# A change to a kernel

A Trainium2 kernel in raw Bass. Each change is traced through the code before it is run; then its result is given, and at the end why.

## The inputs

From the reference program:

~~~python
D_MODEL = 1024
BATCH = 1
SEQ = 2048
DEPTH = 1
DEC_BATCH = 1
DEC_SEQ = 64
PAST_LEN = 128
CHUNK = 64
MIX_WIDTH = D_MODEL
ATTN_WIDTH = MIX_WIDTH // 2
POOL_WIDTH = MIX_WIDTH - ATTN_WIDTH
HEAD_DIM = 64
N_HEADS = ATTN_WIDTH // HEAD_DIM
POOL_WINDOWS = (2, 4, 8, 16)
N_POOL_GROUPS = len(POOL_WINDOWS)
POOL_GROUP = POOL_WIDTH // N_POOL_GROUPS
POOL_HIST = max(POOL_WINDOWS) - 1
Q_BLOCK = 128
EPS = 1e-6
IN_COLS = 4 * ATTN_WIDTH + N_HEADS + 2 * POOL_WIDTH
kernel_name = "fox_pool_hybrid_stream_step"
_drawn_inputs = setup_inputs
def setup_inputs(seed: int = 0) -> dict:
    key = jax.random.key(seed)
    ks = jax.random.split(key, 20)
    f32 = jnp.float32
    D = D_MODEL
    nrm = lambda k, s: jax.random.normal(k, s, f32)
    return {
        "x_prompt": nrm(ks[0], (BATCH, SEQ, D)),
        "x_sample": nrm(ks[1], (DEC_BATCH, DEC_SEQ, D)),
        "c_prompt": nrm(ks[2], (BATCH, D)),
        "c_sample": nrm(ks[3], (DEC_BATCH, D)),
        "cache_k": nrm(ks[4], (DEPTH, DEC_BATCH, PAST_LEN, N_HEADS, HEAD_DIM)),
        "cache_v": nrm(ks[5], (DEPTH, DEC_BATCH, PAST_LEN, N_HEADS, HEAD_DIM)),
        "cache_logf": jax.nn.log_sigmoid(nrm(ks[6], (DEPTH, DEC_BATCH, PAST_LEN, N_HEADS)) + 2.0),
        "state_pool": nrm(ks[7], (DEPTH, DEC_BATCH, POOL_HIST, POOL_WIDTH)),
        "norm_g": 1.0 + 0.05 * nrm(ks[8], (DEPTH, D)),
        "w_ada": 0.3 * D ** -0.5 * nrm(ks[9], (DEPTH, D, 3 * D)),
        "b_ada": 0.02 * nrm(ks[10], (DEPTH, 3 * D)),
        "w_in": D ** -0.5 * nrm(ks[11], (DEPTH, D, IN_COLS)),
        "b_f": 0.1 * nrm(ks[12], (DEPTH, N_HEADS)),
        "w_pool": POOL_GROUP ** -0.5 * nrm(ks[13], (DEPTH, N_POOL_GROUPS, POOL_GROUP, POOL_GROUP)),
        "pool_scale": 1.0 + 0.1 * nrm(ks[14], (DEPTH, POOL_WIDTH)),
        "w_out": MIX_WIDTH ** -0.5 * nrm(ks[15], (DEPTH, MIX_WIDTH, D)),
        "final_g": 1.0 + 0.05 * nrm(ks[16], (D,)),
    }
def setup_inputs(seed=0):
    import zlib
    import numpy as np
    out = dict(_drawn_inputs(seed))
    spreads = {}
    factors = {'cache_k': 8.0, 'cache_v': 8.0, 'cache_logf': 8.0, 'state_pool': 8.0, 'pool_scale': 7.873}
    for name, (base, spread) in spreads.items():
        noise = np.random.default_rng([zlib.crc32(name.encode()), seed]).standard_normal(out[name].shape)
        drawn = base * np.exp(spread * noise) if base else spread * noise
        out[name] = __import__('jax').numpy.asarray(drawn.astype(out[name].dtype))
    for name, factor in factors.items():
        out[name] = (out[name] * factor).astype(out[name].dtype)
    return out
~~~

## The kernel

This version passes the check below. Parts that the changes do not touch are left out, as marked.

~~~python
from contextlib import ExitStack
import concourse.bass as bass
from concourse import mybir
F32 = mybir.dt.float32
F32R = mybir.dt.float32r
BF16 = mybir.dt.bfloat16
ALU = mybir.AluOpType
ACT = mybir.ActivationFunctionType
AX = mybir.AxisListType.X
P = 128
D = 1024
KT = D // P
# ... lines 13 to 18 stand in the diff
GROUPS = 4
WINDOWS = (2, 4, 8, 16)
HIST = 15
A = 512
T = SEQ + DEC
TC = T + PAST
# ... lines 25 to 31 stand in the diff
COL_U = COL_F + HEADS
COL_PG = COL_U + A
ROW_CP, ROW_CS, ROW_G, ROW_B, ROW_PS, NROWS = 0, 8, 16, 24, 48, 52
class Scope(ExitStack):
    def __init__(self, nc, tag):
        super().__init__()
        self.nc, self.tag = nc, tag
    def sb(self, name, shape, dt=F32):
        return self.enter_context(self.nc.sbuf_tensor(f"{self.tag}_{name}", shape, dt))
    def ps(self, name, shape, dt=F32):
        return self.enter_context(self.nc.psum_tensor(f"{self.tag}_{name}", shape, dt))
    def sem(self, name):
        return self.enter_context(self.nc.semaphore(f"{self.tag}_{name}"))
def raw(x):
    return x.bitcast(F32)
class Tile:
    def __init__(self, n, kind, g):
        self.n, self.kind, self.g = n, kind, g
        base = {"K": COL_K, "Q": COL_Q, "U": COL_U, "PG": COL_PG, "AG": COL_AG}[kind]
# ... lines 51 to 55 left out
        self.c0, self.n = CHUNKS[c]
class Use:
    def __init__(self, j, slots):
        self.j, self.slot, self.turn = j, j % slots, j // slots
# ... lines 60 to 63 left out
NT = NQ + 1
PARTS = [(p * 512, 512) for p in range(4)] + [(SEQ, DEC)]
NP = len(PARTS)
U_DEC = HIST + SEQ
U_ALL = U_DEC + HIST + DEC
VC = A + HEADS
ACC_RING, M_RING, F_RING, ROW_RING, HL_RING, D_RING = 5, 3, 2, 2, 2, 2
# ... lines 71 to 103 left out
M_USES = uses(lambda kind, x: kind in ("cache", "state", "f_sum", "f_turn", "k_rows", "mix", "tails"), M_RING)
# ... lines 105 to 125 left out
ROW_USES = {key: Use(j, ROW_RING) for key, j in ROW_EV.items()}
# ... lines 127 to 131 left out
def load_qk(sp, dram, bufs, h, landed, which=range(QK_PARTS)):
    pair, e = divmod(h, 2)
    lo, hi, top = e * DH, (e + 1) * DH, DH + 4
    q, k = dram["q"], dram["k"]
    qa, qb, ka, kb = bufs
# ... lines 137 to 142 left out
        dst, src = parts[n]
        sp.dma_start(raw(dst), src).then_inc(landed, 16)
def stage_project(nc, io, keep, dram):
    ODD = [1.0 / n for n in (15, 13, 11, 9, 7, 5, 3)]
    NM = NT * HEADS
    HALF = A // 2
    V_HALF = ((0, HALF + HEADS), (HALF + HEADS, VC))
    GATE_AT = 3
    with Scope(nc, "prj") as s:
# ... lines 152 to 156 left out
        st = s.sb("st", [P, 6, NT])
# ... lines 158 to 167 left out
        wphi, wplo, u, gsc, sa, sb_ = (keep[n] for n in ("wphi", "wplo", "u", "gsc", "sa", "sb"))
        dhi, dlo, of = keep["dhi"], keep["dlo"], keep["of"]
        lx, cum, fs, fhi, fr = (keep[n] for n in ("lx", "cum", "fs", "fhi", "fr"))
        with Scope(nc, "val") as a:
# ... lines 172 to 178 stand in the diff
            wraw = b.sb("wraw", [P, KT, P])
            whi, wlo = [None] * 2, [None] * 2
            for n in range(2):
                whi[n] = b.sb(f"whi{n}", [P, KT, P], F32R)
                wlo[n] = b.sb(f"wlo{n}", [P, KT, P], F32R)
            row = [b.sb(f"row{n}", [P, 512]) for n in range(ROW_RING)]
# ... lines 185 to 196 left out
        (rows_in, const, turned, cols_ok, silu_ok, m_full, m_row, m_col, ab, g_in, gb_in,
         g_full, g_ok, g_out, small_in, w_hi, w_lo, sq, var, rs, nr, xn_ok, xturn, hf_ok,
         hi_ok, lo_ok, v_full, vf_ok, vhi_ok, vlo_ok, cv_in) = (s.sem(n) for n in names)
        ada_in = [s.sem(f"ada_in{k}") for k in range(KT)]
        vw_in = [s.sem(f"vw_in{k}") for k in range(2)]
        x_in = [s.sem(f"x_in{n}") for n in range(2)]
# ... lines 203 to 212 stand in the diff
        hl_out = [s.sem(f"hl_out{n}") for n in range(HL_RING)]
        cols, ident = keep["cols"], keep["ident"]
        rows = ah[0:NROWS, KT - 1, 528:528 + P]
        slab = al[:, :, 0:2 * D]
        graw = ah[:, :, D:2 * D]
        vraw = ah[:, :, D - VC:D]
        QUAD = [slice(32 * n, 32 * n + 2) for n in range(4)]
# ... lines 220 to 222 left out
        pair = sc[:, :].rearrange("p (w k) -> p k w", w=2)
        win = io["w_in"][0].rearrange("(k p) n -> p k n", p=P)
        wada = io["w_ada"][0].rearrange("(k p) n -> p k n", p=P)
        GATE_SLOT = (GATE_AT + 2) % 2
# ... lines 227 to 305 left out
        def _(sp):
# ... lines 307 to 340 left out
            for kind, x in PROJECT_EVENTS:
# ... lines 342 to 392 left out
                elif kind == "tails":
                    use = ROW_USES["tails", x]
                    m_wait(sp, m_free, ("tails", x), 1)
                    dst = io["pool_prompt"][0, 0] if x == 0 else io["pool_sample"][0, 0]
# ... lines 397 to 399 left out
            sp.wait_ge(f_out, 16 * 22)
            for n in range(2):
                sp.wait_ge(hl_out[n], 32 * sum(1 for v in HL_USES.values() if v.slot == n))
                sp.wait_ge(row_out[n], 16 * sum(row_dmas(k) for k, v in ROW_USES.items() if v.slot == n))
# ... lines 404 to 420 stand in the diff
                    pool.memset(early[:, g, t:t + 1], w / min(t + 1, w)).then_inc(early_ok, 1)
            for t in range(NT):
                n = rows_of(t)
# ... lines 424 to 429 stand in the diff
                                   ALU.subtract).then_inc(wt_lo, 1)
        @block.tensor
        def _(pe):
            def turn(t):
# ... lines 434 to 441 left out
                for k in range(KT):
                    mm = pe.transpose(xps[b][:, k * P:k * P + n], xn[t % 2][0:n, k * P:(k + 1) * P], ident[0:n, 0:n])
                mm.then_inc(xturn, 1)
            def gate():
                pe.wait_ge(g_in, 64)
                pe.wait_ge(hf_ok, KT * (GATE_AT + 1))
                for k in range(KT):
                    for n in range(4):
                        cs = slice(n * 256, (n + 1) * 256)
                        mm = pe.matmul(xps[GATE_SLOT][QUAD[n], cs], pair[:, k, :], graw[:, k, cs],
                                       start=(k == 0), stop=(k == KT - 1))
                mm.then_inc(g_full, 1)
            def value(t):
# ... lines 455 to 459 left out
                for h, w, split in ((hhi, vhi_w, w_hi), (hhi, vlo_w, w_lo), (hlo, vhi_w, w_lo)):
                    if h is hlo:
                        pe.wait_ge(lo_ok, t + 1)
                    for k in range(KT):
                        if t == 0:
                            pe.wait_ge(split, k + 1 if h is hhi else KT)
                        for half, (a0, a1) in enumerate(V_HALF):
                            mm = pe.matmul(vps[t % 2][0:n, half, 0:a1 - a0], h[:, k, ts], w[:, k, a0:a1],
# ... lines 468 to 474 stand in the diff
                pe.wait_ge(ada_in[k], 16)
                for n in range(4):
                    mm = pe.matmul(ada[n][QUAD[n], :], pair[:, k, :], slab[:, k, n * 512:(n + 1) * 512],
# ... lines 478 to 482 left out
            for n in range(2 * KT):
                q = n // 4
                mm = pe.transpose(ada[q][:, n % 4 * 2:n % 4 * 2 + 2], mrow[q][:, n % 4 * P:(n % 4 + 1) * P], ident[QUAD[q], QUAD[q]])
# ... lines 486 to 608 left out
            def weights(n):
                act.wait_ge(wt_in, 16 * (n + 1))
                if n >= 2:
                    act.wait_ge(full, NCH * (n - 1))
                act.activation(whi[n % 2][:, :, :], wraw[:, :, :], ACT.Copy).then_inc(wt_hi, 1)
# ... lines 614 to 919 left out
        self.index, self.head, self.groups = index, head, groups
        self.rows = slice(4 * groups[0], 4 * groups[-1] + 4)
        self.pair, self.e = divmod(head, 2)
# ... lines 923 to 925 left out
        self.step, self.row, self.m, self.q0 = step, row, m, q0
        self.w0, self.k0, self.n, self.b = w0, k0, n, b
        self.mask0, self.last = mask0, last
class Piece:
    def __init__(self, step, c, row, m, part, w0, n):
        self.step, self.c, self.row, self.m, self.part, self.w0, self.n = step, c, row, m, part, w0, n
class Unit:
    def __init__(self, step, out, c, tile, w0, keys, q0, width, skip):
        self.step, self.out, self.c, self.tile, self.w0, self.keys = step, out, c, tile, w0, keys
        self.q0, self.width, self.skip, self.n = q0, width, skip, width - skip
        self.dec = tile >= NQ
        self.first = self.last = False
class Out:
    def __init__(self, step, q0, width):
        self.step, self.q0, self.width, self.cols = step, q0, width, slice(q0, q0 + width)
NR = NQ + 1
PIECE = 1024
STEP_GROUPS = ((0, 1), (2,), (3,))
NG = len(STEP_GROUPS)
STEPS = [Step(NG * h + n, h, groups) for h in range(HEADS) for n, groups in enumerate(STEP_GROUPS)]
BLOCKS, PIECES, UNITS, OUTS = [], [], [], []
# ... lines 947 to 957 left out
        for row in range(4 * c + 3, 4 * c - 1, -1):
# ... lines 959 to 976 left out
        u.first = n == 0 or st.units[n - 1].out is not u.out
        u.last = n == len(st.units) - 1 or st.units[n + 1].out is not u.out
        if u.last:
            u.out.last_unit = u
for _st in STEPS:
    plan(_st)
class Slice:
    def __init__(self, k):
# ... lines 985 to 1018 stand in the diff
            return max(at("value", x.last_unit.i), at("add", x.i - O_RING))
        if kind == "low":
            return at("high", x.i)
        if kind == "add":
# ... lines 1023 to 1037 stand in the diff
            return 275 + 83 * x.n // 100, 170
        if kind in ("w_high", "w_low"):
            return (930 if kind == "w_high" else 1130), 150
# ... lines 1041 to 1046 stand in the diff
        for _ in range(todo):
            best = None
            for (engine, kind), table in tables.items():
# ... lines 1050 to 1069 stand in the diff
    with Scope(nc, "att") as s:
        o_raw, o_lo = keep["o_raw"], keep["o_lo"]
        with Scope(nc, "ohi") as a:
            o_hi = a.sb("w", [P, KT, D], F32R)
        qk = [keep["qk"], (s.sb("qa1", [P, T], F32R), s.sb("qb1", [KQ, T], F32R),
                           s.sb("ka1", [P, TC], F32R), s.sb("kb1", [KQ, TC], F32R))]
        qa, qb, ka, kb = ([x[n] for x in qk] for n in range(4))
        with Scope(nc, "gat") as a:
            gate = a.sb("gate", [P, 2, D])
            st_ = a.sb("st", [P, 6, NT])
# ... lines 1080 to 1082 left out
        with Scope(nc, "zin") as a:
# ... lines 1084 to 1087 left out
            y = a.sb("y", [P, 2, D])
            o = a.sb("o", [P, 2, D])
            fg = a.sb("fg", [P, D])
            junk = a.sb("junk", [P, D], BF16)
# ... lines 1092 to 1102 stand in the diff
        ag = [s.sb(f"ag{n}", [P, 512]) for n in range(2)]
        zhi = [s.sb(f"zhi{n}", [P, 512], F32R) for n in range(2)]
        zlo = [s.sb(f"zlo{n}", [P, 512], F32R) for n in range(2)]
        sps = [s.ps(f"sps{n}", [P, 512]) for n in range(S_RING)]
        tps = [s.ps(f"tps{n}", [P, 512]) for n in range(T_RING)]
        ops = [s.ps(f"ops{n}", [P, 512]) for n in range(O_RING)]
# ... lines 1109 to 1125 stand in the diff
        full_h = (full0, full1)
        acc = [[sps[0], sps[1]], [tps[0], tps[1]]]
        W = [P] * NQ + [DEC]
        TOKENS = [0, 1, NQ] + list(range(2, NQ))
# ... lines 1130 to 1136 left out
        def weights(st, row, w0, n):
            at = {0: 512 * row, 1: 4 * 512 + (row % 4) * 1024, 2: (row % 4) * 1536, 3: (row % 4) * 2048, 4: 4 * 512 + 4 * 1024}[row // 4]
            at += ARENA - SIZES[st.index % NG] if st.index % 2 else 0
            return wts[0:DEC if row == NQ else P, at + w0:at + w0 + n]
        def rows_done(st):
            return sum(sum(b.last for b in x.blocks) for x in STEPS[:st.index + 1])
        def gates(out):
            return NS * out.step.pair + out.i % NS
# ... lines 1145 to 1158 left out
        def rec_out(sp, st):
            sp.wait_ge(rect_ok, st.index + 1)
            h, e, r, first = st.head, st.e, st.rows, 0 in st.groups
            at = rec_at(P * r.start)
# ... lines 1163 to 1172 stand in the diff
                    sp.wait_ge(g_lo, n - 1)
                sp.dma_start(ag[n % 2][:, 0:out.width], dram["ag"][st.pair, :, out.cols]).then_inc(rb_in[n % 2], 16)
                for e in range(2):
                    sp.dma_start(rb[n % 2][halves(e)[0], 0:out.width],
                                 dram["rden"][2 * st.pair + e, rec_at(out.q0):rec_at(out.q0) + out.width].partition_broadcast(DH)).then_inc(rb_in[n % 2], 16)
                if n >= 1:
                    gate_out(sp, n - 1)
# ... lines 1180 to 1184 left out
        def z_gate(t):
            order = [out.q0 for out in OUTS if out.step.pair == PAIRS - 1 and out.step.e == 1]
            return LAST + order.index(SEQ if t == NQ else 512 * (t // 4))
        def load_token(sp, i):
            t = TOKENS[i]
            b, n, c0, g = i % 2, W[t], t * P, z_gate(t)
# ... lines 1191 to 1200 left out
        def _(sp):
# ... lines 1202 to 1207 left out
            load_v(sp, 1)
            for st in STEPS:
                if st is STEPS[-1]:
                    sp.wait_ge(t_full, STEPS[-2].units[-1].i + 1)
# ... lines 1212 to 1217 stand in the diff
                    load_qk(sp, dram, qk[st.e], st.head + 2, qk_in[st.e])
                elif at == NG - 1 and st.head + 2 == HEADS:
                    sp.wait_ge(s_full, st.blocks[-1].i + 1)
                    for n in range(2):
                        k = slice(n * KT // 2, (n + 1) * KT // 2)
                        sp.dma_start(o_raw[:, k, :], wv[:, k, :]).then_inc(w_in, 16)
                elif at == 0 and st.head >= 1:
                    sp.wait_ge(val_ok, STEPS[st.index - 1].units[-1].i + 1)
                    if st.head < HEADS - 1:
                        load_v(sp, st.head + 1)
# ... lines 1228 to 1234 stand in the diff
            for i in range(2, len(TOKENS)):
                load_token(sp, i)
                if i == 3:
                    gate_out(sp, NS * PAIRS - 1)
            for n in range(2):
                sp.wait_ge(z_out[n], 32 * (NS * PAIRS // 2))
# ... lines 1241 to 1244 left out
        def _(pe):
            for kind, x in ORDER["PE"]:
                st = x.step
                h, e = st.head, st.e
                if kind == "score":
                    if x is BLOCKS[0]:
                        pe.wait_ge(keep["qk0_in"], QK)
                    elif h >= 1 and x is STEPS[NG * h].blocks[0]:
                        pe.wait_ge(qk_in[e], QK * (h // 2 + e))
                    if x.i >= S_RING:
                        pe.wait_ge(s_free, x.i - S_RING + 1)
# ... lines 1256 to 1271 stand in the diff
                    else:
                        for t in range(x.skip // P, 4):
                            mm = pe.transpose(bank[:, t * P:(t + 1) * P], weights(st, 4 * x.c + t, x.w0, P),
                                              keep["ident"][:, :])
                    mm.then_inc(t_full, 1)
                elif kind == "value":
                    if h == 0 and x.i in FIRST_UNITS:
                        c = FIRST_UNITS.index(x.i)
                        pe.wait_ge(v0_in[c], 16 * (3 if c == 0 else 1))
                    elif h >= 1 and x is STEPS[NG * h].units[0]:
# ... lines 1282 to 1288 stand in the diff
                        mm = pe.matmul(bank[:, x.skip:x.width], vt[e][0:x.keys, x.tile, :],
                                       part[b][0:x.keys, x.skip:x.width],
# ... lines 1291 to 1297 stand in the diff
                if i >= 2:
# ... lines 1299 to 1306 stand in the diff
                            out = acc[b][m][0:n, :]
                            pe.matmul(out, zh[b][:, k, 0:n], o_hi[:, k, cols], start=(k == 0), stop=False)
                            pe.matmul(out, zh[b][:, k, 0:n], o_lo[:, k, cols], start=False, stop=False)
                            mm = pe.matmul(out, zl[b][:, k, 0:n], o_hi[:, k, cols], start=False, stop=(k == KT - 1))
                        else:
                            pe.matmul(acc[b][m][:, :], zh[b][:, k, :], o_hi[:, k, cols], start=(k == 0), stop=False)
                            mm = pe.matmul(acc[b][m][:, :], zh[b][:, k, :], o_lo[:, k, cols], start=False, stop=(k == KT - 1))
# ... lines 1314 to 1316 left out
        def _(act):
            for kind, x in ORDER["ACT"]:
# ... lines 1319 to 1325 left out
                if kind == "exp":
                    act.wait_ge(row_ok, rows_done(st) - sum(b.last for b in st.blocks) + 1
                                + [b.row for b in st.blocks if b.last].index(x.row))
                    if x.i == st.pieces[0].i and st.index >= 2 * NG:
                        act.wait_ge(rec_ok, st.index - 2 * NG + 1)
# ... lines 1331 to 1336 stand in the diff
                        act.wait_ge(val_ok, x.i - W_RING + 1)
                    act.activation(whi[x.i % W_RING][0:x.keys, x.skip:x.width], tps[x.i % T_RING][0:x.keys, x.skip:x.width],
                                   ACT.Copy).then_inc(hi_ok, 1)
                elif kind == "out":
                    b = x.i % O_RING
                    main, low = halves(e)
# ... lines 1343 to 1379 left out
        def _(dve):
            for kind, x in ORDER["DVE"]:
                if kind == "w_low":
                    dve.wait_ge(w_hi, x.i + 1)
                    dve.tensor_tensor(o_lo[:, x.i, :], o_raw[:, x.i, :], raw(o_hi[:, x.i, :]), ALU.subtract).then_inc(w_lo, 1)
                    continue
                st = x.step if kind != "den" else x
                e = st.e
                if kind == "score":
# ... lines 1389 to 1398 stand in the diff
                elif kind == "low":
                    b = x.i % W_RING
                    dve.wait_ge(hi_ok, x.i + 1)
                    dve.tensor_tensor(wlo[b][0:x.keys, x.skip:x.width], tps[x.i % T_RING][0:x.keys, x.skip:x.width],
                                      raw(whi[b][0:x.keys, x.skip:x.width]), ALU.subtract).then_inc(lo_ok, 1)
                elif kind == "add":
# ... lines 1405 to 1407 left out
                    if st.pair >= 1:
                        dve.wait_ge(g_lo, gates(x) - NS + 1)
                    dve.tensor_tensor(att[main, x.cols], ops[b][main, 0:x.width], tmp[main, b, 0:x.width],
                                      ALU.add).then_inc(out_ok, 1)
# ... lines 1412 to 1430 stand in the diff
                which = 0 if t < NQ else 1
                r = [st_[0:n, j, i:i + 1] for j in range(6)]
                def residual(m):
                    cols = slice(m * 512, (m + 1) * 512)
# ... lines 1435 to 1439 left out
                for m in range(2):
                    cols = slice(m * 512, (m + 1) * 512)
# ... lines 1442 to 1477 left out
                if i < LAST_TILE:
                    if i >= 2:
                        dve.wait_ge(y_out[b], 16 * (i // 2))
                    dve.scalar_tensor_tensor(out=o[0:n, b, :], in0=y[0:n, b, :], scalar=r[4], in1=fg[0:n, :],
                                             op0=ALU.mult, op1=ALU.mult).then_inc(o_ok, 1)
                else:
# ... lines 1484 to 1508 stand in the diff
        ("k_prompt", (1, 1, SEQ, HEADS, DH)), ("v_prompt", (1, 1, SEQ, HEADS, DH)), ("logf_prompt", (1, 1, SEQ, HEADS)),
        ("pool_prompt", (1, 1, HIST, A)),
        ("k_sample", (1, 1, DEC, HEADS, DH)), ("v_sample", (1, 1, DEC, HEADS, DH)), ("logf_sample", (1, 1, DEC, HEADS)),
        ("pool_sample", (1, 1, HIST, A))]
_SCRATCH = {"v": [NQ + 2, P, HEADS * P], "k": [PAIRS, 2, P, TC], "q": [PAIRS, 2, P, T], "ag": [PAIRS, P, T],
            "fqp": [4, HEADS, SEQ], "fqd": [4, HEADS, DEC], "fkp": [4, HEADS, SEQ], "fkd": [4, HEADS, DEC + PAST],
            "gate": [2, D], "z": [2, KT, P, T], "rden": [HEADS, T + DEC]}
def build(nc, io):
# ... lines 1517 to 1526 stand in the diff
        with Scope(nc, "til") as b:
            keep["wphi"] = b.sb("wphi", [P, GROUPS, P], F32R)
            keep["wplo"] = b.sb("wplo", [P, GROUPS, P], F32R)
# ... lines 1530 to 1538 left out
            keep["sb"] = b.sb("sb", [P, HIST + 512])
# ... lines 1540 to 1545 left out
            keep["o_raw"] = a.sb("w", [P, KT, D])
        with Scope(nc, "olo") as a:
            keep["o_lo"] = a.sb("w", [P, KT, D], F32R)
# ... lines 1549 to 1558 left out
def kernel(**inputs):
# ... lines 1560 to 1564 left out
    for name in _IN:
        a = np.ascontiguousarray(inputs[name])
        arrays[f"in_{name}"] = a
        io[name] = nc.dram_tensor(f"in_{name}", a.shape, mybir.dt.from_np(a.dtype), kind="ExternalInput").ap()
    for name, shape in _OUT:
        io[name] = nc.dram_tensor(f"out_{name}", shape, F32, kind="ExternalOutput").ap()
# ... lines 1571 to 1573 left out
~~~

## The check

Each version is built for the chip and then run in the instruction-level simulator with its race detector on. The run must end, and the outputs must be finite and agree with the reference within bounds. A version can fail by a data race, a semaphore race, a deadlock, NaN or inf, wrong values, a read of memory that it has not written, or a refusal by the build. The simulator fills memory that was never written with NaN and refuses most reads of bytes that still belong to an earlier tile. The race detector takes semaphore waits and drains, with what follows from them, as order. Queue order serves between TensorE's matmuls and transposes, except in the row-tile case below; on another engine it does not order a compute instruction's write after an earlier compute instruction's read, whatever the distance. It also counts as data races, when nothing orders them, two engines on one PSUM bank and 32-partition quadrant, reads included; two matmuls from different row tiles of one tiling mode into one bank and quadrant; and two Pool instructions in which different Q7 cores both read or both write the same 16 partitions, the cores being counted from each operand's start partition. A wait on an engine's compute instruction covers its earlier compute instructions. Most reads of SBUF or PSUM bytes last written under another tensor's name are refused, padding included.

## Change 1, to the kernel above

~~~diff
--- before.py
+++ after.py
@@ -13,6 +13,7 @@
 SEQ = 2048
 DEC = 64
 PAST = 128
+MASK_COLS = DEC + 4 * P
 HEADS = 8
 DH = 64
 PAIRS = HEADS // 2
@@ -25,7 +26,7 @@
 NQ = SEQ // P
 EPS = 1e-6
 SCALE = 1.0 / 8.0
-MASKED = -1e30
+MASKED, LOWEST = -1e30, -3e38
 CHUNKS = [(0, 512), (512, 512), (1024, 512), (1536, 288), (1824, 288)]
 NCH = len(CHUNKS)
 COL_Q, COL_K, COL_V, COL_AG, COL_F = 0, A, 2 * A, 3 * A, 4 * A
@@ -172,7 +173,7 @@
             xt = a.sb("xt", [P, 2, D])
             xn = [keep["xn0"], a.sb("xn1", [P, D])]
             hf = a.sb("hf", [P, 2, D])
-            junk = a.sb("junk", [P, D], BF16)
+            junk = keep["junk"]
             vf = a.sb("vf", [P, 2, 512])
             vs = a.sb("vs", [P, 2, HEADS, P], F32R)
         with Scope(nc, "til") as b:
@@ -203,10 +204,10 @@
         v_out = [s.sem(f"v_out{n}") for n in range(2)]
         vs_out = [s.sem(f"vs_out{n}") for n in range(2)]
         names = ("wt_in", "wt_hi", "wt_lo", "full", "free_a", "free_d", "split_hi", "kf_ok", "m_done", "m_free", "wp_in", "wp_ok",
-                 "early_ok", "ck_in", "sp_in", "f_step", "f_exp", "f_ok", "f_hi", "f_part", "f_out",
+                 "early_ok", "masked", "ck_in", "sp_in", "f_step", "f_exp", "f_ok", "f_hi", "f_part", "f_out",
                  "d_step", "d_ok", "z_hi", "z_lo", "fill")
         (wt_in, wt_hi, wt_lo, full, free_a, free_d, split_hi, kf_ok, m_done, m_free, wp_in, wp_ok,
-         early_ok, ck_in, sp_in, f_step, f_exp, f_ok, f_hi, f_part, f_out,
+         early_ok, masked, ck_in, sp_in, f_step, f_exp, f_ok, f_hi, f_part, f_out,
          d_step, d_ok, z_hi, z_lo, fill) = (s.sem(f"t_{n}") for n in names)
         of_out = keep["of_out"]
         row_out = [s.sem(f"row_out{n}") for n in range(ROW_RING)]
@@ -404,17 +405,12 @@
         @block.gpsimd
         def _(pool):
             pool.memset(ident[:, :], 0.0).then_inc(const, 1)
-            pool.memset(keep["mask"][:, :], 0.0).then_inc(const, 1)
             pool.memset(one[:, :], 1.0).then_inc(const, 1)
-            pool.wait_ge(const, 3)
+            pool.wait_ge(const, 2)
             pool.affine_select(out=ident[:, :], in_=ident[:, :], compare_op=ALU.not_equal, fill=1.0, base=0,
                                pattern=[[-1, P]], channel_multiplier=1).then_inc(const, 1)
-            pool.affine_select(out=keep["mask"][:, :], in_=keep["mask"][:, :], compare_op=ALU.is_ge, fill=MASKED,
-                               base=0, pattern=[[-1, P]], channel_multiplier=1).then_inc(const, 1)
             pool.affine_select(out=tri[:, :], in_=one[:, :], compare_op=ALU.is_ge, fill=0.0,
                                base=0, pattern=[[1, P]], channel_multiplier=-1).then_inc(const, 1)
-            pool.wait_ge(const, 6)
-            pool.tensor_copy(keep["identb"][:, :], ident[:, :]).then_inc(const, 1)
             pool.memset(fx[:, :, :], 0.0).then_inc(fill, 1)
             for g, w in enumerate(WINDOWS):
                 for t in range(HIST + 1):
@@ -424,6 +420,12 @@
                 pool.wait_ge(hi_ok, t + 1)
                 pool.tensor_tensor(hlo[:, :, t * P:t * P + n], hf[:, t % 2, :].rearrange("p (k c) -> p k c", k=KT)[:, :, 0:n],
                                    raw(hhi[:, :, t * P:t * P + n]), ALU.subtract).then_inc(lo_ok, 1)
+            pool.wait_ge(sq, NT)
+            pool.memset(keep["mask"][:, :], 0.0).then_inc(masked, 1)
+            pool.wait_ge(masked, 1)
+            for c0, n in ((0, DEC), (DEC + 3 * P, P)):
+                pool.affine_select(out=keep["mask"][:, c0:c0 + n], in_=keep["mask"][:, c0:c0 + n], compare_op=ALU.is_ge, fill=MASKED,
+                                   base=0, pattern=[[-1, n]], channel_multiplier=1).then_inc(masked, 1)
             for t in TILES:
                 pool.wait_ge(wt_hi, t.n + 1)
                 pool.tensor_tensor(wlo[t.n % 2][:, :, :], wraw[:, :, :], raw(whi[t.n % 2][:, :, :]),
@@ -468,7 +470,7 @@
                                            start=(k == 0 and h is hhi and w is vhi_w), stop=(k == KT - 1 and h is hlo))
                 mm.then_inc(v_full, 1)
             pe.wait_ge(rows_in, 80)
-            pe.wait_ge(const, 4)
+            pe.wait_ge(const, 3)
             pe.transpose(ada[0][:, 0:NROWS], rows[:, :], ident[0:NROWS, 0:NROWS]).then_inc(turned, 1)
             pe.wait_ge(silu_ok, 1)
             for k in range(KT):
@@ -985,34 +987,59 @@
         self.i = k
 W_OUT = [Slice(k) for k in range(KT)]
 S_RING, T_RING, W_RING, O_RING = 3, 3, 6, 2
+F_UNITS = 2
+W_DVE = KT // 2
+POOL_UNITS = [u.i for u in UNITS if u.i % 4 == 3 and not u.dec and not u.skip and u.step.index < len(STEPS) - 1]
+GATED = [out for out in OUTS if out.step.e == 1]
+GATE_LAG = 6000
+def gate_step(st):
+    return st.index + (st.head < HEADS - 1)
+def dve_units(i):
+    return i + 1 - sum(j <= i for j in POOL_UNITS)
 LAST_PIECE = {u.i: max(p.i for p in u.step.pieces if p.c == u.c and (p.row == NQ) == u.dec and p.w0 <= u.w0) for u in UNITS}
 ROW_END = {(b.step.index, b.row): b.i for b in BLOCKS if b.last}
 NEVER = 1 << 40
 class Plan:
-    PRIORITY = {"PE": ("turn", "score", "value"), "ACT": ("out", "high", "exp", "w_high"), "DVE": ("low", "add", "score", "den", "w_low")}
+    PRIORITY = {"PE": ("turn", "value", "score"), "ACT": ("out", "high", "exp", "w_high"), "DVE": ("low", "add", "score", "den", "w_low"),
+                "POOL": ("p_high", "p_low", "g_lo", "g_z", "g_hi", "g_mul", "w_plow")}
     def __init__(self):
         self.end, self.next = {}, {}
-        self.free = {"PE": 0, "ACT": 0, "DVE": 0}
-        self.order = {"PE": [], "ACT": [], "DVE": []}
+        self.free = {"PE": 0, "ACT": 0, "DVE": 0, "POOL": 0}
+        self.order = {"PE": [], "ACT": [], "DVE": [], "POOL": []}
         self.short = False
-        self.tables = {"turn": UNITS, "value": UNITS, "high": UNITS, "low": UNITS, "out": OUTS, "add": OUTS, "exp": PIECES, "den": STEPS,
-                       "w_high": W_OUT, "w_low": W_OUT}
+        self.tables = {"turn": UNITS, "value": UNITS, "high": UNITS, "out": OUTS,
+                       "low": [u for u in UNITS if u.i not in POOL_UNITS], "p_high": [UNITS[i] for i in POOL_UNITS],
+                       "p_low": [UNITS[i] for i in POOL_UNITS], "g_mul": GATED, "g_hi": GATED, "g_z": GATED, "g_lo": GATED, "add": OUTS, "exp": PIECES, "den": STEPS,
+                       "w_high": W_OUT, "w_low": W_OUT[:W_DVE], "w_plow": W_OUT[W_DVE:]}
     def at(self, what, i):
         return self.end.get((what, i), NEVER) if i >= 0 else 0
+    def turned(self, i):
+        return self.at("high" if i in POOL_UNITS else "low", i)
+    def halved(self, i):
+        return self.at("p_low" if i in POOL_UNITS else "low", i)
     def arrived(self, x, c):
         return 3000 + 700 * c if x.step.head == 0 else 0
     def ready(self, engine, kind, x):
         at = self.at
         if kind == "turn":
-            return max(at("exp", LAST_PIECE[x.i]), at("low", x.i - T_RING))
+            return max(at("exp", LAST_PIECE[x.i]), self.turned(x.i - T_RING))
         if kind == "value":
-            return max(at("low", x.i), at("add", x.out.i - O_RING) if x.first else 0, self.arrived(x, x.c))
+            return max(self.halved(x.i), at("add", x.out.i - O_RING) if x.first else 0, self.arrived(x, x.c))
         if kind == "score" and engine == "PE":
             return at("copied", x.i - S_RING)
         if kind == "score":
             return max(at("score", x.i), at("turn", STEPS[x.step.index - 2].units[-1].i) if x.step.index >= 2 else 0)
         if kind == "high":
+            if x.i in POOL_UNITS:
+                r = POOL_UNITS.index(x.i)
+                return max(at("turn", x.i), at("p_low", POOL_UNITS[r - F_UNITS]) if r >= F_UNITS else 0)
             return max(at("turn", x.i), at("value", x.i - W_RING))
+        if kind == "p_high":
+            return max(at("high", x.i), at("value", x.i - W_RING))
+        if kind == "g_mul":
+            return max(at("add", x.i), at("den", gate_step(x.step)) + GATE_LAG)
+        if kind in ("p_low", "g_hi", "g_z", "g_lo"):
+            return at({"p_low": "p_high", "g_hi": "g_mul", "g_z": "g_hi", "g_lo": "g_z"}[kind], x.i)
         if kind == "exp":
             return at("copied", ROW_END[x.step.index, x.row])
         if kind == "out":
@@ -1023,15 +1050,18 @@
             return at("out", x.i)
         if kind == "w_high":
             return at("score", BLOCKS[-1].i)
-        if kind == "w_low":
+        if kind in ("w_low", "w_plow"):
             return at("w_high", x.i)
         return at("exp", x.pieces[-1].i)
     def cost(self, engine, kind, x):
         if kind == "turn":
             return 90 * (1 if x.dec else 4 - x.skip // P) + 20, 200
         if kind == "value" or (kind == "score" and engine == "PE"):
-            mask = 50 if kind == "score" and x.last else 0
-            return 24 + 6 * x.n // 7 + mask + (80 if self.short else 0), 200
+            return 24 + 9 * x.n // 10 + (80 if self.short else 0), 200
+        if kind == "w_plow":
+            return 2400, 150
+        if engine == "POOL":
+            return (650 if kind == "p_high" else 1300 if kind == "p_low" else 30 + 5 * x.width // 2), 130
         if kind in ("high", "out"):
             return 75 + 83 * (x.n if kind == "high" else x.width) // 100, 170
         if kind == "exp":
@@ -1041,6 +1071,11 @@
         if kind == "den":
             return 300, 130
         return (165 if kind == "score" and x.last else 65) + 207 * (x.width if kind == "add" else x.n) // 200, 130
+    def rank(self, engine, kind, x, t):
+        if engine != "PE" or kind != "score":
+            return self.PRIORITY[engine].index(kind)
+        waiting = sum(self.at("copied", i) > t for i in range(max(0, x.i - S_RING), x.i))
+        return -1 if waiting < 1 else 0.5 if waiting < 2 else 2
     def run(self):
         tables = {(e, k): self.tables.get(k, BLOCKS) for e, kinds in self.PRIORITY.items() for k in kinds}
         todo = sum(len(t) for t in tables.values())
@@ -1050,20 +1085,23 @@
                 n = self.next.get((engine, kind), 0)
                 if n < len(table):
                     begin = max(self.free[engine], self.ready(engine, kind, table[n]))
-                    key = (begin, self.PRIORITY[engine].index(kind))
+                    key = (begin, self.rank(engine, kind, table[n], begin))
                     if best is None or key < best[0]:
                         best = (key, engine, kind, table[n])
             (begin, _), engine, kind, x = best
             cost, latency = self.cost(engine, kind, x)
             self.free[engine] = begin + cost
             if engine == "PE":
-                self.short = kind == "turn" or (kind == "score" and x.last)
+                self.short = kind == "turn"
             name = "copied" if (engine, kind) == ("DVE", "score") else kind
             self.end[name, x.index if kind == "den" else x.i] = begin + cost + latency
             self.next[engine, kind] = self.next.get((engine, kind), 0) + 1
             self.order[engine].append((kind, x))
         return self.order
 ORDER = Plan().run()
+def mask_of(x):
+    at = 0 if x.row == NQ else DEC + 3 * P - x.mask0
+    return slice(at, at + x.n)
 def stage_finish(nc, io, keep, dram):
     KQ = DH + 4
     NB, NU, NO = len(BLOCKS), len(UNITS), len(OUTS)
@@ -1092,11 +1130,12 @@
         wts = s.sb("wts", [P, ARENA])
         whi = [s.sb(f"whi{n}", [P, 512], F32R) for n in range(W_RING)]
         wlo = [s.sb(f"wlo{n}", [P, 512], F32R) for n in range(W_RING)]
+        wf = [s.sb(f"wf{n}", [P, 512]) for n in range(F_UNITS)]
         top = s.sb("top", [P, 2, NR, 4])
         nm = s.sb("nm", [P, 2, NR])
         den = s.sb("den", [P, 2, NR, 2])
-        rec = s.sb("rec", [P, 2, NG, 32])
-        rec_t = s.sb("rec_t", [P, 2, NG, 32])
+        rec = s.sb("rec", [P, NG, 32])
+        rec_t = s.sb("rec_t", [P, NG, 32])
         tmp = s.sb("tmp", [P, 2, 512])
         att = s.sb("att", [P, T])
         rb = [s.sb(f"rb{n}", [P, 512]) for n in range(2)]
@@ -1109,17 +1148,18 @@
         qk_in = [s.sem(f"qk_in{e}") for e in range(2)]
         v_in = [s.sem(f"v_in{e}") for e in range(2)]
         names = ("s_full", "s_free", "row_ok", "exp_ok", "t_full", "hi_ok", "lo_ok", "val_ok", "low_out", "out_ok",
-                 "den_sum", "rec_zero", "rec_ok", "rect_ok", "g_mul", "g_hi", "g_z", "g_lo")
+                 "den_sum", "rec_zero", "rec_ok", "rect_ok", "p_hi", "p_ok", "g_mul", "g_hi", "g_z", "g_lo")
         (s_full, s_free, row_ok, exp_ok, t_full, hi_ok, lo_ok, val_ok, low_out, out_ok,
-         den_sum, rec_zero, rec_ok, rect_ok, g_mul, g_hi, g_z, g_lo) = (s.sem(n) for n in names)
-        rd_out, rb_in, z_out = ([s.sem(f"{n}{e}") for e in range(2)] for n in ("rd_out", "rb_in", "z_out"))
+         den_sum, rec_zero, rec_ok, rect_ok, p_hi, p_ok, g_mul, g_hi, g_z, g_lo) = (s.sem(n) for n in names)
+        rb_in, z_out = ([s.sem(f"{n}{e}") for e in range(2)] for n in ("rb_in", "z_out"))
+        rd_out = [s.sem(f"rd_out{n}") for n in range(NG)]
         QK, V = 16 * 10, 16 * 3
-        NS, NRD = 5, 4 * NG
+        NS = 5
         v0_in = [s.sem(f"v0_in{c}") for c in range(4)]
         names = ("w_in", "w_hi", "w_lo", "p_in", "fg_in", "full0", "full1", "yg", "yr", "sq", "var", "rs", "nr", "o_ok",
-                 "d_low", "yd", "var0", "o_half", "o_half2", "y_last")
+                 "w_plo", "d_low", "yd", "var0", "o_half", "o_half2", "y_last")
         w_in, w_hi, w_lo, p_in, fg_in, full0, full1, yg, yr, sq, var, rs, nr, o_ok, \
-            d_low, yd, var0, o_half, o_half2, y_last = (s.sem(f"f_{n}") for n in names)
+            w_plo, d_low, yd, var0, o_half, o_half2, y_last = (s.sem(f"f_{n}") for n in names)
         z_in = [s.sem(f"z_in{n}") for n in range(2)]
         x_in = [s.sem(f"x_in{n}") for n in range(2)]
         y_out = [s.sem(f"y_out{n}") for n in range(2)]
@@ -1163,10 +1203,9 @@
             for b in range(4):
                 n = r.stop - r.start + (first and b < 2)
                 dst = dram["rden"][h, at:at + P * n].rearrange("(t b c) -> b t c", b=4, c=32)[b]
-                sp.dma_start(dst, rec_t[32 * b:32 * b + n, e, st.index % NG, :]).then_inc(rd_out[e], 16)
+                sp.dma_start(dst, rec_t[32 * b:32 * b + n, st.index % NG, :]).then_inc(rd_out[st.index % NG], 16)
         def gate_in(sp, st):
-            sp.wait_ge(rd_out[0], 16 * NRD * (st.pair + 1))
-            sp.wait_ge(rd_out[1], 64 * (NG * st.pair + st.index % NG + 1))
+            sp.wait_ge(rd_out[st.index % NG], 128 * (st.pair + 1))
             for out in st.outs:
                 n = gates(out)
                 if n >= 2:
@@ -1212,6 +1251,8 @@
                     load_token(sp, 0)
                     load_token(sp, 1)
                 rec_out(sp, st)
+                if st.index and STEPS[st.index - 1].e == 1 and gate_step(STEPS[st.index - 1]) == st.index:
+                    gate_in(sp, STEPS[st.index - 1])
                 at = st.index % NG
                 if at == NG - 1 and st.head + 2 < HEADS:
                     sp.wait_ge(s_full, st.blocks[-1].i + 1)
@@ -1228,7 +1269,7 @@
                     else:
                         for which in range(2):
                             sp.dma_start(gate[:, which, :], dram["gate"][which].partition_broadcast(P)).then_inc(p_in, 16)
-                if st.e == 1:
+                if st.e == 1 and gate_step(st) == st.index:
                     gate_in(sp, st)
             sp.wait_ge(t_full, NU)
             sp.dma_start(fg[:, :], io["final_g"].partition_broadcast(P)).then_inc(fg_in, 16)
@@ -1256,16 +1297,15 @@
                     bank = sps[x.i % S_RING]
                     q, k = slice(x.q0, x.q0 + x.m), slice(x.k0, x.k0 + x.n)
                     pe.matmul(bank[0:x.m, 0:x.n], qa[e][:, q], ka[e][:, k], start=True, stop=False)
-                    mm = pe.matmul(bank[0:x.m, 0:x.n], qb[e][:, q], kb[e][:, k], start=False, stop=not x.last)
-                    if x.last:
-                        mm = pe.matmul(bank[0:x.m, x.mask0:x.mask0 + x.m], keep["identb"][0:x.m, 0:x.m],
-                                       keep["mask"][0:x.m, 0:x.m], start=False, stop=True)
+                    mm = pe.matmul(bank[0:x.m, 0:x.n], qb[e][:, q], kb[e][:, k], start=False, stop=True)
                     mm.then_inc(s_full, 1)
                 elif kind == "turn":
                     need = max(p.i for p in st.pieces if p.c == x.c and (p.row == NQ) == x.dec and p.w0 <= x.w0)
                     pe.wait_ge(exp_ok, need + 1)
-                    if x.i >= T_RING:
-                        pe.wait_ge(lo_ok, x.i - T_RING + 1)
+                    if x.i - T_RING in POOL_UNITS:
+                        pe.wait_ge(hi_ok, x.i - T_RING + 1)
+                    elif x.i >= T_RING:
+                        pe.wait_ge(lo_ok, dve_units(x.i - T_RING))
                     bank = tps[x.i % T_RING]
                     if x.dec:
                         mm = pe.transpose(bank[0:x.keys, 0:DEC], weights(st, NQ, x.w0, x.keys), keep["ident"][0:DEC, 0:DEC])
@@ -1282,7 +1322,10 @@
                         pe.wait_ge(v_in[e], V * (h // 2 + e))
                     if x.first and x.out.i >= O_RING:
                         pe.wait_ge(out_ok, x.out.i - O_RING + 1)
-                    pe.wait_ge(lo_ok, x.i + 1)
+                    if x.i in POOL_UNITS:
+                        pe.wait_ge(p_ok, POOL_UNITS.index(x.i) + 1)
+                    else:
+                        pe.wait_ge(lo_ok, dve_units(x.i))
                     bank = ops[x.out.i % O_RING]
                     b = x.i % W_RING
                     for part in (whi, wlo):
@@ -1291,7 +1334,7 @@
                                        start=(x.first and part is whi), stop=(x.last and part is wlo))
                     mm.then_inc(val_ok, 1)
             pe.wait_ge(s_free, NB)
-            pe.wait_ge(lo_ok, NU)
+            pe.wait_ge(lo_ok, dve_units(NU - 1))
             for i, t in enumerate(TOKENS):
                 b, n = i % 2, W[t]
                 pe.wait_ge(z_in[b], 32 * (i // 2 + 1))
@@ -1299,8 +1342,10 @@
                     pe.wait_ge(yg, 2 * (i - 1))
                 turns = [(k, (0, 1)) for k in range(KT)] if i < LAST_TILE else [(k, (m,)) for m in range(2) for k in range(KT)]
                 for k, halves_ in turns:
-                    if i == 0:
+                    if i == 0 and k < W_DVE:
                         pe.wait_ge(w_lo, k + 1)
+                    elif i == 0:
+                        pe.wait_ge(w_plo, k - W_DVE + 1)
                     for m in halves_:
                         cols = slice(m * 512, (m + 1) * 512)
                         if t < NQ:
@@ -1331,6 +1376,12 @@
                     w = weights(st, x.row, x.w0, x.n)
                     act.activation(w, w, ACT.Exp, bias=nm[0:x.m, e, x.row:x.row + 1],
                                    accum_out=den[0:x.m, e, x.row, x.part:x.part + 1]).then_inc(exp_ok, 1)
+                elif kind == "high" and x.i in POOL_UNITS:
+                    r = POOL_UNITS.index(x.i)
+                    act.wait_ge(t_full, x.i + 1)
+                    if r >= F_UNITS:
+                        act.wait_ge(p_ok, r - F_UNITS + 1)
+                    act.activation(wf[r % F_UNITS][:, :], tps[x.i % T_RING][:, :], ACT.Copy).then_inc(hi_ok, 1)
                 elif kind == "high":
                     act.wait_ge(t_full, x.i + 1)
                     if x.i >= W_RING:
@@ -1389,10 +1440,12 @@
                     dve.wait_ge(s_full, x.i + 1)
                     if x is st.blocks[0] and st.index >= 2:
                         dve.wait_ge(t_full, STEPS[st.index - 2].units[-1].i + 1)
-                    dve.tensor_scalar(weights(st, x.row, x.w0, x.n), sps[x.i % S_RING][0:x.m, 0:x.n],
-                                      1.0, None, ALU.mult, ALU.max,
-                                      accum_out=top[0:x.m, e, x.row, x.b:x.b + 1]).then_inc(s_free, 1)
-                    if x.last:
+                    w, src, most = weights(st, x.row, x.w0, x.n), sps[x.i % S_RING][0:x.m, 0:x.n], top[0:x.m, e, x.row, x.b:x.b + 1]
+                    if not x.last:
+                        dve.tensor_scalar(w, src, 1.0, None, ALU.mult, ALU.max, accum_out=most).then_inc(s_free, 1)
+                    else:
+                        dve.tensor_tensor_reduce(w, src, keep["mask"][0:x.m, mask_of(x)], 1.0, LOWEST, ALU.add, ALU.max,
+                                                 accum_out=most).then_inc(s_free, 1)
                         dve.wait_ge(s_free, x.i + 1)
                         dve.tensor_reduce(nm[0:x.m, e, x.row:x.row + 1], top[0:x.m, e, x.row, 0:x.b + 1], AX, ALU.max,
                                           negate=True).then_inc(row_ok, 1)
@@ -1412,19 +1465,20 @@
                 elif kind == "den":
                     r = x.rows
                     dve.wait_ge(exp_ok, x.pieces[-1].i + 1)
-                    if x.index % NG == 0 and x.head >= 2:
-                        dve.wait_ge(rd_out[e], 16 * NRD * (x.head // 2))
                     if x.index % NG >= 1:
                         dve.tensor_tensor(den[:, e, r, 0], den[:, e, r, 0], den[:, e, r, 1], ALU.add).then_inc(den_sum, 1)
                         dve.wait_ge(den_sum, 2 * x.head + x.index % NG)
                     at, n = x.index % NG, r.stop - r.start
                     if x.index == 0:
                         dve.wait_ge(rec_zero, 1)
+                    elif x.index >= NG:
+                        dve.wait_ge(rect_ok, x.index - NG + 1)
+                        dve.wait_ge(rd_out[at], 64 * x.head)
                     if at == 0:
-                        dve.reciprocal(rec[0:DEC, e, at, n:n + 1], den[0:DEC, e, NQ:NR, 0])
-                    dve.reciprocal(rec[:, e, at, 0:n], den[:, e, r, 0]).then_inc(rec_ok, 1)
+                        dve.reciprocal(rec[0:DEC, at, n:n + 1], den[0:DEC, e, NQ:NR, 0])
+                    dve.reciprocal(rec[:, at, 0:n], den[:, e, r, 0]).then_inc(rec_ok, 1)
                     dve.wait_ge(rec_ok, x.index + 1)
-                    dve.transpose(rec_t[:, e, at, :], rec[:, e, at, :]).then_inc(rect_ok, 1)
+                    dve.transpose(rec_t[:, at, :], rec[:, at, :]).then_inc(rect_ok, 1)
             dve.wait_ge(p_in, 32)
             for i, t in enumerate(TOKENS):
                 b, n = i % 2, W[t]
@@ -1484,25 +1538,43 @@
                     dve.tensor_scalar(o[0:n, b, 0:512], o[0:n, b, 0:512], r[4], None, ALU.mult).then_inc(o_half, 1)
         @block.gpsimd
         def _(pool):
-            pool.memset(rec[:, :, :, :], 0.0).then_inc(rec_zero, 1)
-            for out in OUTS:
-                if out.step.e == 0:
+            pool.memset(rec[:, :, :], 0.0).then_inc(rec_zero, 1)
+            for kind, x in ORDER["POOL"]:
+                if kind in ("p_high", "p_low"):
+                    r, b = POOL_UNITS.index(x.i), x.i % W_RING
+                    if kind == "p_high":
+                        pool.wait_ge(hi_ok, x.i + 1)
+                        if x.i >= W_RING:
+                            pool.wait_ge(val_ok, x.i - W_RING + 1)
+                        pool.tensor_copy(whi[b][:, :], wf[r % F_UNITS][:, :]).then_inc(p_hi, 1)
+                    else:
+                        pool.wait_ge(p_hi, r + 1)
+                        pool.tensor_tensor(wlo[b][:, :], wf[r % F_UNITS][:, :], raw(whi[b][:, :]), ALU.subtract).then_inc(p_ok, 1)
                     continue
-                pair, cols = out.step.pair, out.cols
-                n = gates(out)
-                hi, lo = zhi[n % 2][:, 0:out.width], zlo[n % 2][:, 0:out.width]
-                a, r = ag[n % 2][:, 0:out.width], rb[n % 2][:, 0:out.width]
-                pool.wait_ge(rb_in[n % 2], 48 * (n // 2 + 1))
-                pool.tensor_tensor(a, a, r, ALU.mult).then_inc(g_mul, 1)
-                pool.wait_ge(out_ok, out.i + 1)
-                pool.wait_ge(g_mul, n + 1)
-                if n >= 2:
-                    pool.wait_ge(z_out[n % 2], 32 * (n // 2))
-                pool.tensor_tensor(hi, a, att[:, cols], ALU.mult).then_inc(g_hi, 1)
-                pool.tensor_tensor(r, a, att[:, cols], ALU.mult).then_inc(g_z, 1)
-                pool.wait_ge(g_hi, n + 1)
-                pool.wait_ge(g_z, n + 1)
-                pool.tensor_tensor(lo, r, raw(hi), ALU.subtract).then_inc(g_lo, 1)
+                if kind == "w_plow":
+                    pool.wait_ge(w_hi, x.i + 1)
+                    pool.tensor_tensor(o_lo[:, x.i, :], o_raw[:, x.i, :], raw(o_hi[:, x.i, :]), ALU.subtract).then_inc(w_plo, 1)
+                    continue
+                n, cols = gates(x), x.cols
+                hi, lo = zhi[n % 2][:, 0:x.width], zlo[n % 2][:, 0:x.width]
+                a, r = ag[n % 2][:, 0:x.width], rb[n % 2][:, 0:x.width]
+                if kind == "g_mul":
+                    pool.wait_ge(rb_in[n % 2], 48 * (n // 2 + 1))
+                    pool.tensor_tensor(a, a, r, ALU.mult).then_inc(g_mul, 1)
+                elif kind == "g_hi":
+                    pool.wait_ge(out_ok, x.i + 1)
+                    pool.wait_ge(g_mul, n + 1)
+                    if n >= 2:
+                        pool.wait_ge(z_out[n % 2], 32 * (n // 2))
+                    pool.tensor_tensor(hi, a, att[:, cols], ALU.mult).then_inc(g_hi, 1)
+                elif kind == "g_z":
+                    pool.wait_ge(out_ok, x.i + 1)
+                    pool.wait_ge(g_mul, n + 1)
+                    pool.tensor_tensor(r, a, att[:, cols], ALU.mult).then_inc(g_z, 1)
+                else:
+                    pool.wait_ge(g_hi, n + 1)
+                    pool.wait_ge(g_z, n + 1)
+                    pool.tensor_tensor(lo, r, raw(hi), ALU.subtract).then_inc(g_lo, 1)
 _IN = ["x_prompt", "x_sample", "c_prompt", "c_sample", "cache_k", "cache_v", "cache_logf", "state_pool",
        "norm_g", "w_ada", "b_ada", "w_in", "b_f", "w_pool", "pool_scale", "w_out", "final_g"]
 _OUT = [("y_prompt", (1, SEQ, D)), ("y_sample", (1, DEC, D)),
@@ -1517,10 +1589,13 @@
     dram = {n: nc.dram_tensor(f"scratch_{n}", s, F32, kind="Internal").ap() for n, s in _SCRATCH.items()}
     with Scope(nc, "keep") as s:
         keep = {
-            "ident": s.sb("ident", [P, P]), "identb": s.sb("identb", [P, P], BF16), "mask": s.sb("mask", [P, P], BF16),
+            "ident": s.sb("ident", [P, P]),
             "cols": s.sb("cols", [P, NROWS]),
             "shift": s.sb("shift", [P, KT, 2]), "scale": s.sb("scale", [P, KT, 2]),
         }
+        with Scope(nc, "sqr") as a:
+            keep["junk"] = a.sb("junk", [P, D], BF16)
+        keep["mask"] = s.sb("mask", [P, MASK_COLS])
         with Scope(nc, "val") as a:
             keep["vhi_w"] = a.sb("vhi_w", [P, KT, VC], F32R)
             keep["vlo_w"] = a.sb("vlo_w", [P, KT, VC], F32R)
~~~

### Trace

1. Hunks in order.
 - `MASK_COLS` = 64 + 512 = 576, and `LOWEST` is added.
 - `junk` moves to `keep`, and semaphore `masked` is added.
 - Pool's const chain shrinks; `mask` is built after `sq`. PE waits `const` 3.
 - The plan gains a POOL engine, `POOL_UNITS`, new ranks and `mask_of`.
 - `wf` is added; `rec`/`rec_t` lose the e axis; semaphores `p_hi`, `p_ok`, `w_plo` and three `rd_out` appear.
 - SP delays `gate_in`.
 - PE drops the mask matmul, and the turn, value and tail waits change.
 - ACT gets a pool form of `high`.
 - DVE gets `tensor_tensor_reduce` and new den waits.
 - Pool follows `ORDER["POOL"]`.
 - `identb` goes; `mask` is allocated after a closed scope holding `junk`.

2. `const`: memset ident 1, memset one 2, wait 2, select ident 3, select tri 4. PE's `wait_ge(const, 3)` is met by the ident select, as 4 was before. `tri` now completes at 4; its readers' waits are in lines left out. `fill` comes later on Pool, and a wait on it covers tri. Nothing printed waits above 4.

3. Do `junk` (1024 bf16, 2048 B) and `mask` (576 fp32, 2304 B) collide? The scope closes first, so both begin at the same address. Pool waits `sq` 17 before the memset, and NT = 17 tiles. The whole 576 columns are then written under the name `mask`, with `masked` 1 before the two selects. The `sq` producers are left out; with one per tile the last junk write is covered. The selects are read only in the next stage, across the same block end that `identb` crossed.

4. Mask geometry. The selects cover columns 0..63 and 448..575, keeping p - c >= 0; 64..447 stay zero. A prompt row with `mask0` = 384 and n = 512 gives 64..575, whose last 128 columns are the triangle. `mask0` = 0 gives 448..575. The decode row starts at 0; "fkd" has DEC + PAST columns, so n = 192 gives a 64-wide triangle and then zeros. All agree with the removed matmul, provided the last block ends at the diagonal.

5. `tensor_tensor_reduce(w, src, mask, 1.0, LOWEST, ADD, MAX, accum_out)`: one PSUM input and one SBUF input, both from partition 0. The Trainium skill's PSUM page allows VectorE at most one PSUM tensor input, so the operands are legal. The start -3e38 lies below -1e30, so the maximum is right, and masked exponentials become 0. The builder's argument order is not shown.

6. Turn banks. Unit 6 uses bank 0, whose unit 3 may be a pool unit: it waits `hi_ok` 4, since ACT is then the only reader of that bank. Unit 7 looks at unit 4: `dve_units(4)` = 5 - 1 = 4 if 3 is in the list, which is the number of DVE lows done. The tail wait on `dve_units(NU-1)` includes the last unit, which is never a pool unit, and its DVE low waited `hi_ok` NU. The accumulator banks are free.

7. `wf` and the W ring. ACT for r = 2 waits `p_ok` 1, so both Pool reads of slot 0 are over (`p_low` 0 follows `p_high` 0). `p_high` waits `val_ok` x.i - 5 before writing `whi`, `p_low` waits `p_hi` r + 1, and PE waits `p_ok` r + 1. When unit i + 6 is an ACT unit, its `val_ok` wait reaches Pool's writes through PE. Pool units have skip 0 and are not decode, so the full [128, 512] was written.

8. `rec`. den(x) for x >= 3 waits `rect_ok` x - 2 (the transpose of x - 3) and `rd_out[at]` 64·head. Each step adds 4·16 = 64 to its own slot: head 1 waits 64, head 7 waits 448. `gate_in` waits 128·(pair+1), both heads exactly. The zeros from the memset keep the unused columns written; the columns per slot are fixed.

9. Can the gates deadlock? `g_hi` is ready 130 after `g_mul`, so the plan may put `g_mul(n+1)` in the gap. SP issues load n+1 after `g_lo` reaches n, i.e. gate n-1; two gates in flight are allowed. Would `g_mul(n+2)` slip before `g_lo(n)`? After an operation of chain n+1, chain n is past its 130 latency (the shortest operation is 30 + 160 = 190); after one of chain n, chain n+1 is ready. Both outrank `g_mul`, so no third chain enters. `g_hi(n)` needs `gate_out(n-2)`, issued before load n.

10. Among the waits missing from the plan: DVE `add` waits `g_lo` gates - 4, and den waits SP's `rec_out(x-3)`. By the cost table a head takes about 46 us, its steps roughly 12, 14 and 20. The first step of an odd head has three gates, done about 25 us after den(j+1); the add that needs them comes over 30 us after it. den(j+5), fed by `rec_out(j+2)`, is later still. `load_qk` and `load_v` for head h+2 go out well before step j+6. The last head gates in its own step, after its own `rec_out`. No cycle shows.

11. Gate data. `g_hi` and `g_z` both wait `out_ok` and `g_mul` n + 1. `g_z` overwrites `r` after `g_mul` read it. `g_lo` waits both. The `zlo` reuse is covered by the `z_out` wait in the earlier `g_hi` on the same queue. `att` reuse keeps the `g_lo` wait.

12. Output weights. `w_low` covers k 0..3, counts 1..4; `w_plow` covers 4..7, counts `w_plo` 1..4. PE waits k + 1 or k - 3. Both engines wait `w_hi`, so whatever orders `o_lo`'s bytes passes through ACT. Hidden waits on `w_lo` cannot be checked.

13. Space in the finish stage: +2304 - 512 for mask and identb, +4096 for `wf`, -768 for rec: +5120 B. The total cannot be formed. Pool touches SBUF only, and F32R outputs from Pool are already in use.

14. Forecast: no fault is found. The riskiest new access is Pool's mask memset over `junk`, closed by `pool.wait_ge(sq, NT)`; next come the planned Pool queue with its unmodelled waits, and the new reduce call. A pass is expected.

Verdict before the run: it passes the check (chance of passing: 77 in 100).

### Result

The version passed the check. It also gave the right result on a Trainium2 chip.

## Why change 1 passed

A near version failed with a semaphore race:

~~~text
SemaphoreRace: DVE (I-13596) waits for semaphore $205 att_rd_out0 >= 64, which can be met by SP (I-6501) (incremented it to 16), SP (I-6502) (incremented it to 32), SP (I-6503) (incremented it to 48), SP (I-6504) (incremented it to 64) and also by SP (I-6511) (incremented it to 144), SP (I-6512) (incremented it to 160), SP (I-6513) (incremented it to 176), SP (I-6514) (incremented it to 192): on hardware the wait may pass after either.
~~~

From that version to this one:

~~~diff
--- before.py
+++ after.py
@@ -1152,7 +1152,8 @@
         (s_full, s_free, row_ok, exp_ok, t_full, hi_ok, lo_ok, val_ok, low_out, out_ok,
          den_sum, rec_zero, rec_ok, rect_ok, p_hi, p_ok, g_mul, g_hi, g_z, g_lo) = (s.sem(n) for n in names)
-        rd_out, rb_in, z_out = ([s.sem(f"{n}{e}") for e in range(2)] for n in ("rd_out", "rb_in", "z_out"))
+        rb_in, z_out = ([s.sem(f"{n}{e}") for e in range(2)] for n in ("rb_in", "z_out"))
+        rd_out = [s.sem(f"rd_out{n}") for n in range(NG)]
         QK, V = 16 * 10, 16 * 3
-        NS, NRD = 5, 4 * NG
+        NS = 5
         v0_in = [s.sem(f"v0_in{c}") for c in range(4)]
         names = ("w_in", "w_hi", "w_lo", "p_in", "fg_in", "full0", "full1", "yg", "yr", "sq", "var", "rs", "nr", "o_ok",
@@ -1203,8 +1204,7 @@
                 n = r.stop - r.start + (first and b < 2)
                 dst = dram["rden"][h, at:at + P * n].rearrange("(t b c) -> b t c", b=4, c=32)[b]
-                sp.dma_start(dst, rec_t[32 * b:32 * b + n, st.index % NG, :]).then_inc(rd_out[e], 16)
+                sp.dma_start(dst, rec_t[32 * b:32 * b + n, st.index % NG, :]).then_inc(rd_out[st.index % NG], 16)
         def gate_in(sp, st):
-            sp.wait_ge(rd_out[0], 16 * NRD * (st.pair + 1))
-            sp.wait_ge(rd_out[1], 64 * (NG * st.pair + st.index % NG + 1))
+            sp.wait_ge(rd_out[st.index % NG], 128 * (st.pair + 1))
             for out in st.outs:
                 n = gates(out)
@@ -1474,5 +1474,5 @@
                     elif x.index >= NG:
                         dve.wait_ge(rect_ok, x.index - NG + 1)
-                        dve.wait_ge(rd_out[1 - e], 64 * (NG * ((x.head - 1) // 2) + at + 1))
+                        dve.wait_ge(rd_out[at], 64 * x.head)
                     if at == 0:
                         dve.reciprocal(rec[0:DEC, at, n:n + 1], den[0:DEC, e, NQ:NR, 0])
~~~

The place where this could most easily have broken is reuse of the `rec`/`rec_t` slots, now that the parity axis is gone. Head h+1 overwrites a slot that four DMAs of head h read.

The near version counted all three steps of a head on `rd_out[e]`. Its wait for head 1, step 0 works out as `rd_out[1 - e]` >= 64·(3·0 + 0 + 1) = 64, which is the message's wait on `att_rd_out0`. Likely the increments to 16..64 are step 0's and those to 144..192 are step 2's. The message states the rule: increments of either set can meet the wait. The Trainium skill's page "DMA: Bandwidth & Descriptors" says the same: DMAs in flight on one semaphore can fill each other's count.

Here `rd_out[st.index % NG]` gives each slot its own semaphore, and `dve.wait_ge(rd_out[at], 64 * x.head)` precedes both reciprocals. The next 64 on that slot come from `rec_out`, behind `sp.wait_ge(rect_ok, st.index + 1)`, and that `rect_ok` follows this DVE wait. Only earlier increments can therefore meet it.

`gate_in` waits 128·(pair+1). SP issues it after `rec_out` of at most the next step, so before that slot's next DMAs, three steps on.

The trace in hindsight. The forecast was right. Step 8 decided it: 64 per step on its own slot, waits of 64 for head 1 and 448 for head 7, and 128·(pair+1) for the gates all recount. It did not ask whether another step's increments could meet a wait, which is the near version's fault.

Step 3 rested on left-out `sq` producers, step 4 on the unseen block plan, step 5 on an unprinted argument order, step 12 on hidden `w_lo` waits, and step 10 on estimated times. The pass settles for the simulator that the mask reuse, the reduce call, the space and the Pool order hold. The separate chip run gave right results.

To carry over. When a change shares a buffer slot between steps whose DMAs overlap, check that every increment on the completion semaphore which a wait does not count is ordered after that wait or after the increments it counted; a semaphore for each slot is one way to get this.
